# A change to a kernel

A Trainium2 kernel in raw Bass. Each change is traced through the code before it is run; then its result is given, and at the end why.

## The inputs

From the reference program:

~~~python
D_MODEL = 1024
BATCH = 1
SEQ = 1024
DEPTH = 1
BRANCH_WIDTH = D_MODEL // 2
N_BRANCHES = 3
GM_CHUNK = 128
GM_GROUPS = 8
GM_GROUP_DIM = BRANCH_WIDTH // GM_GROUPS
DN_HEADS = 4
DN_HEAD_DIM = BRANCH_WIDTH // DN_HEADS
DN_CHUNK = 64
CONV_WIDTH = 4
SB_HEADS = 8
SB_HEAD_DIM = BRANCH_WIDTH // SB_HEADS
SB_BLOCK = 128
D_FF = 4 * D_MODEL
NORM_EPS = 1e-6
PROJ_SIZES = (BRANCH_WIDTH, BRANCH_WIDTH, BRANCH_WIDTH, BRANCH_WIDTH, BRANCH_WIDTH, BRANCH_WIDTH, DN_HEADS, DN_HEADS, BRANCH_WIDTH, BRANCH_WIDTH, BRANCH_WIDTH, N_BRANCHES * D_MODEL)
P_IN = 9 * BRANCH_WIDTH + 2 * DN_HEADS + N_BRANCHES * D_MODEL
kernel_name = "hybrid_gated_gmlp_deltanet_stickbreaking"
_drawn_inputs = setup_inputs
def setup_inputs(seed: int = 0) -> dict:
    key = jax.random.key(seed)
    ks = jax.random.split(key, 16)
    f32 = jnp.float32
    nrm = lambda k, shp: jax.random.normal(k, shp, f32)
    x = nrm(ks[0], (BATCH, SEQ, D_MODEL))
    norm_g = 1.0 + 0.05 * nrm(ks[1], (DEPTH, 4, D_MODEL))
    w_in = nrm(ks[2], (DEPTH, D_MODEL, P_IN)) * D_MODEL ** -0.5
    b_in = 0.01 * nrm(ks[3], (DEPTH, P_IN))
    sgu_ln_g = 1.0 + 0.05 * nrm(ks[4], (DEPTH, BRANCH_WIDTH))
    sgu_ln_b = 0.01 * nrm(ks[5], (DEPTH, BRANCH_WIDTH))
    w_spatial = nrm(ks[6], (DEPTH, GM_GROUPS, GM_CHUNK, GM_CHUNK)) * GM_CHUNK ** -0.5
    b_spatial = 1.0 + 0.05 * nrm(ks[7], (DEPTH, GM_GROUPS, GM_CHUNK))
    conv_w = nrm(ks[8], (DEPTH, CONV_WIDTH, 3 * BRANCH_WIDTH)) * CONV_WIDTH ** -0.5
    a_log = jnp.log(jax.random.uniform(ks[9], (DEPTH, DN_HEADS), f32, 1.0, 16.0))
    dt = jnp.exp(jax.random.uniform(ks[10], (DEPTH, DN_HEADS), f32, float(np.log(1e-3)), float(np.log(1e-1))))
    dt_bias = dt + jnp.log(-jnp.expm1(-dt))
    dn_norm_g = 1.0 + 0.05 * nrm(ks[11], (DEPTH, DN_HEAD_DIM))
    w_branch = nrm(ks[12], (DEPTH, N_BRANCHES, BRANCH_WIDTH, D_MODEL)) * BRANCH_WIDTH ** -0.5
    w_out = nrm(ks[13], (DEPTH, D_MODEL, D_MODEL)) * D_MODEL ** -0.5
    w_ff1 = nrm(ks[14], (DEPTH, D_MODEL, D_FF)) * D_MODEL ** -0.5
    w_ff2 = nrm(ks[15], (DEPTH, D_FF, D_MODEL)) * D_FF ** -0.5
    return {"x": x, "norm_g": norm_g, "w_in": w_in, "b_in": b_in,
            "sgu_ln_g": sgu_ln_g, "sgu_ln_b": sgu_ln_b, "w_spatial": w_spatial, "b_spatial": b_spatial,
            "conv_w": conv_w, "a_log": a_log, "dt_bias": dt_bias, "dn_norm_g": dn_norm_g,
            "w_branch": w_branch, "w_out": w_out, "w_ff1": w_ff1, "w_ff2": w_ff2}
def setup_inputs(seed=0):
    import zlib
    import numpy as np
    out = dict(_drawn_inputs(seed))
    spreads = {}
    factors = {'b_in': 4.605, 'sgu_ln_g': 4.056, 'sgu_ln_b': 8.0, 'b_spatial': 2.834, 'dn_norm_g': 2.815}
    for name, (base, spread) in spreads.items():
        noise = np.random.default_rng([zlib.crc32(name.encode()), seed]).standard_normal(out[name].shape)
        drawn = base * np.exp(spread * noise) if base else spread * noise
        out[name] = jnp.asarray(drawn.astype(out[name].dtype))
    for name, factor in factors.items():
        out[name] = (out[name] * factor).astype(out[name].dtype)
    return out
~~~

## The kernel

This version passes the check below. Parts that the changes do not touch are left out, as marked.

~~~python
import concourse.bass as bass
from concourse import mybir
from contextlib import ExitStack
import numpy as np
P = 128
D = 1024
S = 1024
KT = D // P
HALF = 512
BW = 512
EPS = 1e-6
NCH = S // P
# ... lines 13 to 23 left out
N_PAIRS = 72
# ... lines 25 to 46 left out
def hybrid_decoder_layer(nc, xT, w_stream, w_bd, w_spT, cols_in, consts_in, outT):
# ... lines 48 to 60 left out
    with top:
# ... lines 62 to 64 left out
        ones = sb("ones", [P, P])
# ... lines 66 to 68 left out
        w_raw = [sb(f"w_raw{s}", [P, KT * P]) for s in range(2)]
        w_hi = [sb(f"w_hi{s}", [P, KT, P], f32r) for s in range(2)]
        w_lo = [sb(f"w_lo{s}", [P, KT, P], f32r) for s in range(2)]
# ... lines 72 to 83 left out
        with scope[0]:
            x_sb = sb("x_sb", [P, KT, S])
        scope[0] = ExitStack()
        with scope[0]:
# ... lines 88 to 92 left out
            f_raw = [sb(f"f_raw{s}", [P, KT * P]) for s in range(2)]
# ... lines 94 to 158 left out
        fw_hi = [act_hi[:, s, :].rearrange("p (k c) -> p k c", k=KT) for s in range(2)]
        fw_lo = [act_lo[:, s, :].rearrange("p (k c) -> p k c", k=KT) for s in range(2)]
# ... lines 161 to 192 left out
        c_bank = bank("cumsum")
# ... lines 194 to 198 left out
        raw_loaded = [sem(f"raw_loaded{s}") for s in range(2)]
        hi_ready = [sem(f"hi_ready{s}") for s in range(2)]
        lo_ready = [sem(f"lo_ready{s}") for s in range(2)]
        blk_done = [sem(f"blk_done{s}") for s in range(2)]
        half_ready = sem("half_ready")
        bank_read = [sem(f"bank_read{s}") for s in range(2)]
        stored = [sem(f"stored{s}") for s in range(2)]
# ... lines 206 to 209 left out
        x_hi, x_lo, x_sq, x_sum = sem("x_hi"), sem("x_lo"), sem("x_sq"), sem("x_sum")
        x_ss, x_ln, x_root = sem("x_ss"), sem("x_ln"), sem("x_root")
        ht_sum, ht_ready, ht_hi, ht_lo = sem("ht_sum"), sem("ht_ready"), sem("ht_hi"), sem("ht_lo")
        x_in = [sem(f"x_in{r}") for r in range(8)]
        gw_load, gu_load = sem("gw_load"), sem("gu_load")
# ... lines 215 to 219 left out
        dn_taken = [sem(f"dn_taken{g}") for g in range(2)]
# ... lines 221 to 224 left out
        dn_root, dn_oroot, dn_yst = sem("dn_root"), sem("dn_oroot"), sem("dn_yst")
# ... lines 226 to 230 left out
        turned, at_read, av_done, av_read, masks_set = (
            sem(n) for n in ("turned", "at_read", "av_done", "av_read", "masks_set"))
        y_stored = [sem(f"y_stored{T}") for T in range(2)]
        g_load = [sem(f"g_load{r}") for r in range(2)]
        g_added, g_total, g_means, g_less, g_squared, g_sqadd, g_ln, g_root = (
            sem(n) for n in ("g_added", "g_total", "g_means", "g_less", "g_squared", "g_sqadd", "g_ln", "g_root"))
        g_scaled, g_normed, g_turned, g_vtr, g_mixed, g_bias, g_out = (
            sem(n) for n in ("g_scaled", "g_normed", "g_turned", "g_vtr", "g_mixed", "g_bias", "g_out"))
        g_masked = sem("g_masked")
        y1_ld, yc_ld = [sem(f"y1_ld{r}") for r in range(2)], [sem(f"yc_ld{k}") for k in range(4)]
        y1_hr, ya_hr, yc_hr = sem("y1_hr"), sem("ya_hr"), sem("yc_hr")
# ... lines 242 to 247 stand in the diff
        o_sq, o_added, o_total, o_ln, o_root = (sem(n) for n in ("o_sq", "o_added", "o_total", "o_ln", "o_root"))
        c_scaled, x1_ready, c_squared, c_added, c_hi, c_lo = (
            sem(n) for n in ("c_scaled", "x1_ready", "c_squared", "c_added", "c_hi", "c_lo"))
        c_total, c_ln, c_root = sem("c_total"), sem("c_ln"), sem("c_root")
        f_sqr, f_hr, f_lr = sem("f_sqr"), sem("f_hr"), sem("f_lr")
# ... lines 253 to 256 left out
        def settle(eng):
            eng.sem_inc(apart, 1)
        def end_phase(eng, k):
            eng.drain().then_inc(phase, 1)
# ... lines 261 to 281 stand in the diff
            t = slice(HALF * hf, HALF * hf + HALF)
            nc.tensor.matmul(g_bank[hf][:], w_hi[s][:, k, :], a_hi[:, k, t], start=(k == 0), stop=False)
            nc.tensor.matmul(g_bank[hf][:], w_hi[s][:, k, :], a_lo[:, k, t], start=False, stop=False)
            last = nc.tensor.matmul(g_bank[hf][:], w_lo[s][:, k, :], a_hi[:, k, t], start=False, stop=(k == KT - 1))
            if k == KT - 1:
                last.then_inc(half_ready if hf == 0 else blk_done[s], 1)
        def product_half(pe, n, s, hf, a_hi, a_lo, fills, ready=None):
            pe.wait_ge(bank_read[hf], 1 + fills)
# ... lines 290 to 298 left out
        def scale_projection(dve, n, s, hf):
            wait_half(dve, n, s, hf, 2 * n + s)
            if hf == 0:
                dve.wait_ge(stored[s], 1 + 16 * n)
            settle(dve)
            t = slice(HALF * hf, HALF * hf + HALF)
            nc.vector.tensor_tensor(stage[s][:, t], g_bank[hf][:], rstd0[:, t], ALU.mult).then_inc(bank_read[hf], 1)
        def finish_projection(act, n, s, hf):
            act.wait_ge(bank_read[hf], 1 + 2 * n + s + 1)
            settle(act)
            t = slice(HALF * hf, HALF * hf + HALF)
# ... lines 310 to 312 left out
        def take_projection(act, n, s, hf, func, shift=0):
            wait_half(act, n, s, hf, 2 * n + s)
            if hf == 0:
                act.wait_ge(stored[s], 1 + 16 * n)
            settle(act)
            nc.scalar.activation(stage[s][:, HALF * hf:HALF * hf + HALF], g_bank[hf][:], func,
                                 bias=cols[:, ds(V_BIN + 2 * (n + shift) + s, 1)]).then_inc(bank_read[hf], 1)
        def store_projection(sp, n, s, early=False, shift=0):
            if early:
                sp.wait_ge(staged[s], 2 * n + 2)
            else:
                sp.wait_ge(bank_read[0], 1 + 2 * n + s + 1)
                sp.wait_ge(bank_read[1], 1 + 2 * n + s + 1)
            sp.dma_start(pT[2 * (n + shift) + s], stage[s][:]).then_inc(stored[s], 16)
        def exp_ln_tables():
            nc.scalar.preload_act_table_set("natural_log_exp_and_others")
        def sp_block(sp, n, s, early=False):
# ... lines 330 to 343 left out
        def split_y1_hi(act, k):
            act.wait_ge(y1_ld[k // 2], 16)
            nc.scalar.activation(y1_hi[:, k, :], y1_lo[:, k, :].bitcast(f32), ACT.Copy).then_inc(y1_hr, 1)
        def split_y1_lo(dve, k):
            dve.wait_ge(y1_hr, k + 1)
            nc.vector.tensor_tensor(y1_lo[:, k, :], y1_lo[:, k, :].bitcast(f32), y1_hi[:, k, :].bitcast(f32), ALU.subtract).then_inc(y_lr[0], 1)
        def split_ya_hi(act, k):
            act.wait_ge(g_out, k + 1)
            nc.scalar.activation(ya_hi[:, k, :], g_y[k % 2][:], ACT.Copy).then_inc(ya_hr, 1)
        def split_ya_lo(dve, k):
            dve.wait_ge(ya_hr, k + 1)
            nc.vector.tensor_tensor(ya_lo[:, k, :], g_y[k % 2][:], ya_hi[:, k, :].bitcast(f32), ALU.subtract).then_inc(y_lr[1], 1)
        def split_yc_hi(act, k):
            act.wait_ge(yc_ld[k], 16)
            nc.scalar.activation(yc_hi[:, k, :], yc_lo[:, k, :].bitcast(f32), ACT.Copy).then_inc(yc_hr, 1)
        def split_yc_lo(dve, k):
            dve.wait_ge(yc_hr, k + 1)
            nc.vector.tensor_tensor(yc_lo[:, k, :], yc_lo[:, k, :].bitcast(f32), yc_hi[:, k, :].bitcast(f32), ALU.subtract).then_inc(y_lr[2], 1)
# ... lines 362 to 380 left out
        def pe_beside(pe, b):
            for step in b.steps():
# ... lines 383 to 385 left out
                if k == 0:
                    pe.wait_ge(bank_read[hf], 1 + 2 * n + s)
# ... lines 388 to 406 left out
        NBK = len(BLOCKS)
# ... lines 408 to 438 left out
        for X in range(4 * NBK):
            near = [block_of(v % NBK)[3] / HALF for v in range(X, X + LEAD + 1) if v < 4 * NBK]
            w = 0.8 + 4.0 * sum(near) / len(near)
            first = 0.0 if X % NBK else 1.6
            AT_SLOTS += [first, w - first]
        AT_SLOTS += [0.0, 2.0]
        FILLS_OUT = 2 * PAIR_OUT + 12
# ... lines 446 to 451 stand in the diff
        def half_of(hf):
            return slice(HALF * hf, HALF * hf + HALF)
        def half_pass(n0):
            return [(b, n0 + b // 2, b % 2) for b in range(8)]
        def half_product(pe, n, s, hf, a_hi, a_lo, fills, ready=None):
            pe.wait_ge(lo_ready[s], n + 1)
            pe.wait_ge(bank_read[s], 1 + fills)
            t = half_of(hf)
            for k in range(KT):
                if ready is not None:
                    pe.wait_ge(*ready(k))
                nc.tensor.matmul(g_bank[s][:], w_hi[s][:, k, :], a_hi[:, k, t], start=(k == 0), stop=False)
                nc.tensor.matmul(g_bank[s][:], w_hi[s][:, k, :], a_lo[:, k, t], start=False, stop=False)
                last = nc.tensor.matmul(g_bank[s][:], w_lo[s][:, k, :], a_hi[:, k, t], start=False, stop=(k == KT - 1))
            last.then_inc(blk_done[s], 1)
        def total_of(pe, hf, squares, added, total):
            pe.wait_ge(*added)
            nc.tensor.matmul(d_bank[hf][:], ones[:], squares[:, half_of(hf)], start=True, stop=True).then_inc(total, 1)
# ... lines 470 to 472 left out
            act.wait_ge(ln, hf + 1)
            nc.scalar.activation(out[:, half_of(hf)], out[:, half_of(hf)], ACT.Exp, scale=-0.5).then_inc(root, 1)
        block = top.enter_context(nc.Block())
# ... lines 476 to 488 stand in the diff
            for s in range(2):
                load_weights(sp, 1, s)
            sp.dma_start(wbd[:], w_bd).then_inc(loaded, 16)
# ... lines 492 to 500 left out
            for n in range(N_PRE, N_SB):
                for s in range(2):
                    sp_block(sp, n, s)
                if n == N_PRE:
                    sp.wait_ge(stored[0], 1 + 16 * (n + 1))
# ... lines 506 to 510 left out
            for s in range(2):
                sp.wait_ge(stored[s], 1 + 16 * N_SB)
# ... lines 513 to 515 left out
            def store_y(i, T):
                sp.wait_ge(av_read, 2 + 8 * i + (4 if T else 8))
                sp.dma_start(yT[8 + i, :, half_of(T)], a_y[:, half_of(T)]).then_inc(y_stored[T], 16)
# ... lines 519 to 535 left out
            for T in range(2):
                sp.wait_ge(y_stored[T], 1 + 16 * 4)
            for s in range(2):
                sp.wait_ge(stored[s], 1 + 16 * PAIR_DN)
# ... lines 540 to 545 left out
            def load_v(r):
                sp.dma_start(g_v[:, 2 * r:2 * r + 2, :], pT[ROW_V[r]:ROW_V[r] + 2].rearrange("k p s -> p k s")).then_inc(g_load[r], 16)
            def store_head(h):
                sp.wait_ge(dn_out, 2 * h + 2)
                sp.dma_start(yT[4 + h], d_o).then_inc(dn_yst, 16)
# ... lines 551 to 555 left out
            for i in range(4):
                for b in range(6):
                    n, s = PAIR_DN + 3 * i + b // 2, b % 2
                    load_weights(sp, n + 1, s, back=-dn_shift(n + 1))
                    if b == 4 and i < 3:
# ... lines 561 to 563 left out
                        for g in range(2):
                            sp.wait_ge(dn_taken[g], 1 + dn_use(i, DN_STAGES.index(f"y{N_LEV - 1}")))
# ... lines 566 to 580 left out
            sp.dma_start(g_w[:], w_spT).then_inc(gw_load, 16)
            for b in range(7):
# ... lines 583 to 587 left out
                if b == 1:
                    sp.wait_ge(dn_yst, 1 + 64)
# ... lines 590 to 605 left out
            for i in range(2):
                for q in range(6):
# ... lines 608 to 610 left out
                    for r in range(4):
                        if (i, q) != (0, 0) or r >= 2:
                            sp.wait_ge(bank_read[r % 2], 1 + 2 * PAIR_BR + 12 * i + 2 * q + r // 2)
# ... lines 614 to 618 left out
            def load_x(r):
                hf, q = divmod(r, 4)
                t = half_of(hf)
                sp.dma_start(x_fin[:, 2 * q:2 * q + 2, t], xT[2 * q:2 * q + 2, :, t].rearrange("k p s -> p k s")).then_inc(x_ld[r], 16)
# ... lines 623 to 629 left out
            sp.wait_ge(ml_ready, 1 + KT)
# ... lines 631 to 651 left out
        def _(act):
            exp_ln_tables()
            act.wait_ge(g_loaded, 16)
            def root0(hf):
                t = slice(HALF * hf, HALF * hf + HALF)
                act.wait_ge(x_ss, hf + 1)
                nc.scalar.activation(rstd0[:, t], d_bank[hf][:], ACT.Ln, scale=1.0 / D, bias=eps).then_inc(x_ln, 1)
                act.wait_ge(x_ln, hf + 1)
                nc.scalar.activation(rstd0[:, t], rstd0[:, t], ACT.Exp, scale=-0.5).then_inc(x_root, 1)
# ... lines 661 to 670 stand in the diff
                        c = 7 * hf + k - 1
                        if c >= 2:
                            act.wait_ge(x_sum, c - 1)
                        nc.scalar.activation(sq0[c % 2][:], x_sb[:, k, t], ACT.Square).then_inc(x_sq, 1)
                    if hf and k in (4, 5):
                        split_hi(act, 1, k - 4, free=True)
            act.wait_ge(ones_set, 2)
            root0(0)
            root0(1)
            act.wait_ge(loaded, 32)
            nc.scalar.activation(wbd_parts[:], ident[:, None, :].broadcast_to([P, KT, P]), ACT.Copy, scale=0.0).then_inc(wbd_zero, 1)
            act.wait_ge(wbd_zero, 1)
            nc.scalar.activation(wbd_parts[:, :, 0:8], wbd[:], ACT.Copy).then_inc(small, 1)
            def normal_upper(k):
                act.wait_ge(ht_ready, k + 1)
                nc.scalar.activation(act_hi[:, k, :], h_t[k % 2][:], ACT.Copy).then_inc(ht_hi, 1)
# ... lines 687 to 689 left out
            for n in range(1, N_PRE):
                for s in range(2):
                    for hf in range(2):
                        finish_projection(act, n, s, hf)
                        if hf:
                            split_hi(act, n + 1, s)
# ... lines 696 to 727 left out
            def take_turned(Y):
# ... lines 729 to 731 left out
                if X >= 1:
                    act.wait_ge(av_done, X)
                nc.scalar.activation(a_AT[u][X % 2][:, 0:n], d_bank[u][:, 0:n], ACT.Copy).then_inc(at_read, 1)
            for X in range(-LEAD, 4 * NBK + 1):
# ... lines 736 to 738 left out
                if X % NBK == 0 and X < 4 * NBK:
                    i = X // NBK
                    for hf in range(2):
                        act.wait_ge(at_vt, 2 * i + hf + 1)
                        act.wait_ge(av_done, 1 + X)
                        nc.scalar.activation(a_v[:, 4 * hf:4 * hf + 4, :], d_bank[hf][:].rearrange("p (n c) -> p n c", c=P),
                                             ACT.Copy).then_inc(at_v, 1)
# ... lines 746 to 762 left out
            def inverse_root(out, use, scale, done):
                for g in range(2):
                    act.wait_ge(dn_prod[g], use)
                    nc.scalar.activation(out[:, HALF * g:HALF * g + HALF], d_bank[g][:], ACT.Ln, scale=scale, bias=eps).then_inc(dn_taken[g], 1)
                for g in range(2):
                    act.wait_ge(dn_taken[g], 1 + use)
# ... lines 769 to 844 left out
            for b in range(4):
                for hf in range(2):
# ... lines 847 to 849 left out
                    nc.scalar.activation(g_vt[:, 4 * hf:4 * hf + 4, :], z_bank[hf][:].rearrange("p (n c) -> p n c", c=P), ACT.Copy).then_inc(g_vtr, 1)
# ... lines 851 to 859 left out
            for i in range(2):
                for q in range(6):
                    n, s = PAIR_BR + 3 * i + q // 2, q % 2
                    for r in range(4):
# ... lines 864 to 866 left out
                        if (i, q) == (0, 1):
                            if r == 0:
                                for v in range(2):
                                    act.wait_ge(stored[v], 1 + 16 * PAIR_BR)
                            split_yc_hi(act, r)
                    split_hi(act, n + 1, s)
                    if q % 3 == 2:
                        for dd in range(2):
# ... lines 875 to 877 left out
                            nc.scalar.activation(tile_of(act_hi, d), m_acc[:, dd, :], ACT.Copy).then_inc(mh_ready, 1)
            exp_ln_tables()
            def take_x1(hf, k):
# ... lines 881 to 886 left out
                nc.scalar.activation(act_hi[:, k, t], mixed[:, k, t], ACT.Copy, scale=cols[:, V_NORM + 16 + k:V_NORM + 17 + k]).then_inc(c_hi, 1)
                act.dma_start(x1T[k, :, t], mixed[:, k, t]).then_inc(x1_st[hf], 16)
            for hf in range(2):
                t = half_of(hf)
                for b, n, s in half_pass(PAIR_OUT + 4 * hf):
                    fill = FILLS_OUT + n - PAIR_OUT
                    act.wait_ge(blk_done[s], n + 1)
                    nc.scalar.activation(mixed[:, b, t], g_bank[s][:], ACT.Copy).then_inc(bank_read[s], 1)
                    split_hi(act, n + 1, s)
                    act.wait_ge(bank_read[s], 1 + fill + 1)
# ... lines 897 to 904 left out
            def ff_upper(blk, hf, slot, count, reads):
                t = half_of(hf)
                act.wait_ge(bank_read[slot], reads)
                nc.scalar.activation(f_t[slot][:], f_t[slot][:], ACT.Square).then_inc(f_sqr, 1)
                act.wait_ge(f_sqr, count + 1)
                nc.scalar.activation(tile_of(f_hi, blk)[:, t], f_t[slot][:], ACT.Copy).then_inc(f_hr, 1)
            for hf in range(2):
# ... lines 912 to 921 left out
                for b, n, s in half_pass(PAIR_FF + 8 * hf + 4):
                    split_hi(act, n + 1, s)
# ... lines 924 to 926 left out
            def ff1(g):
                with act.Fori(0, 4) as i:
                    for s in range(2):
# ... lines 930 to 932 left out
                        split_hi(act, n + 1, s)
            with act.Fori(1, 3) as g:
                ff1(g)
                with act.Fori(0, 4) as i:
                    for s in range(2):
                        split_hi(act, PAIR_FULL - 4 + 8 * g + i + 1, s)
            ff1(3)
            for hf in range(2):
                t = half_of(hf)
                for b, n, s in half_pass(PAIR_LAST + 4 * hf):
                    if n + 1 < N_TURNS:
                        split_hi(act, n + 1, s)
                    act.wait_ge(bank_read[s], 1 + FILLS_LAST + n - PAIR_LAST + 1)
# ... lines 946 to 948 left out
                    if hf and b == 0:
                        inverse_norm(act, 0, root_out, e_total, e_ln, e_root)
            inverse_norm(act, 1, root_out, e_total, e_ln, e_root)
# ... lines 952 to 957 stand in the diff
                nc.tensor.matmul(d_bank[hf][:], ones[:], sum0[:, t], start=True, stop=True).then_inc(x_ss, 1)
            first_banks = (g_bank, z_bank)
            for hf in range(2):
                pe.wait_ge(bank_read[hf], 1)
                t = slice(HALF * hf, HALF * hf + HALF)
                for k in range(KT):
# ... lines 964 to 970 stand in the diff
                        nc.tensor.matmul(o, fw_hi[s][:, k, :], pre_hi[:, k, t], start=(k == 0), stop=False)
                        if s == 0:
# ... lines 973 to 979 stand in the diff
                sum0_product(hf)
            for s in range(2):
                for hf in range(2):
                    pe.wait_ge(bank_read[hf], 1 + 2 + s)
# ... lines 984 to 990 left out
            for hf in range(2):
                t = slice(HALF * hf, HALF * hf + HALF)
# ... lines 993 to 999 left out
            for n in range(NCH):
                for part in range(2):
                    last = nc.tensor.matmul(c_bank[:, 8 * n:8 * n + 8], bdT[:, P * n:P * n + P], ident[0:16, 8 * part:8 * part + 8],
                                            start=(part == 0), stop=(part == 1))
# ... lines 1004 to 1009 left out
            for r, t in enumerate((bd_gc, bd_beta)):
                last = nc.tensor.transpose(c_bank[0:4 * NCH, P * r:P * r + P], t[:].rearrange("p h n -> p (h n)"), ident)
# ... lines 1012 to 1027 left out
            def turn_values(i):
                pe.wait_ge(vT_loaded, 16 * i + 16)
                pe.wait_ge(at_read, 1 + NST * i)
# ... lines 1031 to 1034 left out
            def turn(Y):
# ... lines 1036 to 1040 left out
                else:
                    pe.wait_ge(at_read, 1 + Y - 1)
# ... lines 1043 to 1045 left out
            def weighted_values(X):
                i, x = divmod(X, NBK)
                blk, p, s0, n, off = block_of(x)
                pe.wait_ge(at_read, 1 + 2 * X + 2)
# ... lines 1050 to 1056 left out
                last.then_inc(av_done, 1)
# ... lines 1058 to 1075 left out
            def squares_sum(g, sq, use):
                pe.wait_ge(dn_taken[g], use)
                nc.tensor.matmul(d_bank[g][:], ones[:], sq[:, HALF * g:HALF * g + HALF], start=True, stop=True).then_inc(dn_prod[g], 1)
# ... lines 1079 to 1084 left out
            for i in range(4):
                for x, name in enumerate(DN_STAGES):
                    for g in range(2):
                        pe.wait_ge(dn_taken[g], dn_use(i, x))
# ... lines 1089 to 1119 left out
                for n in range(NCH):
                    o = (z_bank[1] if n < 4 else c_bank)[:, P * (n % 4):P * (n % 4) + P]
                    if n == 1:
                        pe.wait_ge(dn_q, 2 * i + 2)
                        for g in range(2):
                            pe.wait_ge(dn_taken[g], 1 + dn_use(i, NDS - 1))
# ... lines 1126 to 1152 left out
            def channel_sums(of):
                for hf in range(2):
                    nc.tensor.matmul(d_bank[hf][:], ones[:], of[:, HALF * hf:HALF * hf + HALF], start=True, stop=True).then_inc(g_total, 1)
            pe.wait_ge(g_added, 3)
            channel_sums(g_sum)
            pe_beside(pe, b8)
            pe_beside(pe, b8)
# ... lines 1160 to 1166 stand in the diff
                    pe.wait_ge(g_vtr, 2 * b)
                for hf in range(2):
                    for m in range(4):
# ... lines 1170 to 1183 left out
            for i in range(2):
                for q in range(6):
                    n, s = PAIR_BR + 3 * i + q // 2, q % 2
                    pe.wait_ge(lo_ready[s], n + 1)
                    for r in range(4):
                        dd, hf = divmod(r, 2)
                        t = slice(HALF * hf, HALF * hf + HALF)
                        pe.wait_ge(bank_read[hf], 1 + 2 * PAIR_BR + 12 * i + 2 * q + dd)
                        for k in range(4):
# ... lines 1193 to 1195 left out
                            nc.tensor.matmul(g_bank[hf][:], w_hi[s][:, kk, :], y_upper[:, t], start=(k == 0), stop=False)
                            nc.tensor.matmul(g_bank[hf][:], w_hi[s][:, kk, :], y_lower[:, t], start=False, stop=False)
                            last = nc.tensor.matmul(g_bank[hf][:], w_lo[s][:, kk, :], y_upper[:, t], start=False, stop=(k == 3))
                        last.then_inc(half_ready if r < 3 else blk_done[s], 1)
            for hf in range(2):
                for b, n, s in half_pass(PAIR_OUT + 4 * hf):
                    first = (hf, b) == (0, 0)
# ... lines 1203 to 1206 left out
            for hf in range(2):
# ... lines 1208 to 1214 left out
                for b, n, s in half_pass(PAIR_FF + 8 * hf + 4):
                    half_product(pe, n, s, hf, f_hi, f_lo, FILLS_OUT + n - PAIR_OUT,
                                 ready=(lambda k: (f_lr, 1 + 8 * hf + k + 1)) if b == 0 else None)
            def full_block(n, s, a_hi, a_lo, ready=None):
                for hf in range(2):
                    pe.wait_ge(bank_read[hf], 1 + FILLS_FULL + 2 * (n - PAIR_FULL) + s)
# ... lines 1221 to 1232 left out
            with pe.Fori(1, 3) as g:
                ff1(g)
                ff2(g, lambda hf, k: (f_lr, 1 + 16 * g + 2 * k + hf + 1))
            ff1(3)
            for hf in range(2):
                for b, n, s in half_pass(PAIR_LAST + 4 * hf):
                    half_product(pe, n, s, hf, f_hi, f_lo, FILLS_LAST + n - PAIR_LAST,
                                 ready=(lambda k: (f_lr, 1 + 48 + 2 * k + hf + 1)) if b == 0 else None)
                    if hf and b == 0:
                        total_of(pe, 0, sum_sq, (e_added, 1 + 8), e_total)
            total_of(pe, 1, sum_sq, (e_added, 1 + 16), e_total)
        @block.vector
        def _(dve):
# ... lines 1246 to 1259 stand in the diff
            dve.wait_ge(cols_loaded, 16)
            def scale_first(hf, s):
                t = slice(HALF * hf, HALF * hf + HALF)
# ... lines 1263 to 1268 left out
                nc.vector.tensor_tensor(stage[s][:, t], (g_bank if s == 0 else z_bank)[hf][:], rstd0[:, t], ALU.mult).then_inc(bank_read[hf], 1)
            for hf in range(2):
                split_lo(dve, 1, hf)
# ... lines 1272 to 1275 left out
            nc.vector.tensor_tensor(wbd_parts[:, :, 8:16], wbd[:], wbd_parts[:, :, 0:8].bitcast(f32), ALU.subtract).then_inc(small, 1)
            def normal_lower(k):
                dve.wait_ge(ht_hi, k + 1)
                nc.vector.tensor_tensor(act_lo[:, k, :], h_t[k % 2][:], act_hi[:, k, :].bitcast(f32), ALU.subtract).then_inc(ht_lo, 1)
# ... lines 1280 to 1325 left out
            nc.vector.tensor_copy(bd_rows[:], c_bank[0:4 * NCH, 0:2 * P].rearrange("p (r c) -> p r c", c=P)).then_inc(small, 1)
# ... lines 1327 to 1330 left out
            nc.vector.tensor_tensor(a_past[:], lo_incl, ident, ALU.subtract).then_inc(masks_set, 1)
# ... lines 1332 to 1448 left out
            for i in range(4):
                nxt = i < 3
                for x, name in enumerate(DN_STAGES):
                    for g in range(2):
# ... lines 1453 to 1456 left out
                        if name == "gram":
                            nc.vector.tensor_tensor(d_at[:, c, :], p3, d_at[:, c, :], ALU.mult).then_inc(dn_taken[g], 1)
                            if g and i:
                                finish_head(i - 1)
                        elif name == "qk":
                            nc.vector.tensor_tensor(d_qk[:, c, :], p3, d_dt[:, c, :], ALU.mult).then_inc(dn_taken[g], 1)
                        elif name == "kT":
                            nc.vector.tensor_tensor(d_kb[:, c, :], p3, per_row(bd_egc, i, c), ALU.mult)
                            nc.vector.tensor_tensor(d_kt[:, c, :], p3, d_tail[:, c, None].broadcast_to([P, 4, P]), ALU.mult).then_inc(dn_taken[g], 1)
                        elif name == "vT":
                            nc.vector.tensor_tensor(d_vb[:, c, :], p3, per_row(bd_beta, i, c), ALU.mult).then_inc(dn_taken[g], 1)
                            dve.wait_ge(dn_taken[g], 1 + dn_use(i, 0))
                            chained(nc.vector.tensor_tensor(d_TT[:, c, :], d_at[:, c, :], mask(consts[:, C_LEV, :]), ALU.mult))
                            nc.vector.scalar_tensor_tensor(d_TT[:, c, :], d_TT[:, c, :], -1.0, mask(ident), ALU.mult, ALU.add).then_inc(dn_tt[g], 1)
                        if name[0] == "y":
                            nc.vector.tensor_tensor(d_TT[:, c, :], d_TT[:, c, :], p3, ALU.subtract).then_inc(dn_taken[g], 1)
# ... lines 1473 to 1501 left out
                if nxt:
                    scale_q(i + 1)
                    strict_part(i + 1)
# ... lines 1505 to 1513 stand in the diff
            dve_beside(dve, b8)
            for hf in range(2):
                dve.wait_ge(g_total, hf + 1)
                nc.vector.tensor_scalar(g_mean[:, HALF * hf:HALF * hf + HALF], d_bank[hf][:], 1.0 / BW, None, ALU.mult).then_inc(g_means, 1)
            dve.wait_ge(g_means, 2)
            dve.wait_ge(dn_yst, 1 + 64)
            def less_mean(b):
                nc.vector.tensor_tensor(g_v[:, b, :], g_v[:, b, :], g_mean[:], ALU.subtract).then_inc(g_less, 1)
# ... lines 1522 to 1534 left out
            def normal(b):
                n = g_n[b % 2]
                if b >= 2:
                    dve.wait_ge(g_turned, 2 * b - 2)
# ... lines 1539 to 1545 stand in the diff
            for b in range(4):
                if b:
                    split_ya_lo(dve, b - 1)
                dve_beside(dve, b8)
# ... lines 1550 to 1554 left out
                for hf in range(2):
                    t = slice(HALF * hf, HALF * hf + HALF)
# ... lines 1557 to 1565 left out
            for i in range(2):
                for q in range(6):
                    n, s = PAIR_BR + 3 * i + q // 2, q % 2
                    for r in range(4):
# ... lines 1570 to 1577 left out
                        first = q % 3 == 0
                        added = 16 * i + 8 * (q // 3) + 4 * (q % 3 - 1) + r
                        if first:
                            dve.wait_ge(ml_ready, 1 + 4 * i + 2 * (q // 3))
                        else:
                            dve.wait_ge(m_added, added)
                        nc.vector.tensor_tensor(acc if first else m_t[:], g_bank[hf][:], gate[hf][:], ALU.mult).then_inc(bank_read[hf], 1)
                        if not first:
                            dve.wait_ge(bank_read[hf], 1 + 2 * PAIR_BR + uses + 1)
# ... lines 1587 to 1590 left out
                    if q % 3 == 2:
                        for dd in range(2):
                            d = 4 * i + 2 * (q // 3) + dd
                            dve.wait_ge(mh_ready, d + 1)
                            nc.vector.tensor_tensor(tile_of(act_lo, d), m_acc[:, dd, :], tile_of(act_hi, d).bitcast(f32), ALU.subtract).then_inc(ml_ready, 1)
            dve.wait_ge(ml_ready, 1 + KT)
# ... lines 1597 to 1607 left out
            def split_x1(hf, k):
# ... lines 1609 to 1614 left out
                nc.vector.scalar_tensor_tensor(act_lo[:, k, t], mixed[:, k, t], cols[:, V_NORM + 16 + k:V_NORM + 17 + k], act_hi[:, k, t].bitcast(f32),
                                               ALU.mult, ALU.subtract).then_inc(c_lo, 1)
# ... lines 1617 to 1633 left out
            def ff_root(hf, slot, count):
                dve.wait_ge(f_lr, count)
                nc.vector.scalar_tensor_tensor(f_t[slot][:], g_bank[slot][:], 0.0, root_x1[:, half_of(hf)], ALU.max, ALU.mult).then_inc(bank_read[slot], 1)
            def ff_lower(blk, hf, slot, count):
                t = half_of(hf)
                dve.wait_ge(f_hr, count + 1)
                nc.vector.tensor_tensor(tile_of(f_lo, blk)[:, t], f_t[slot][:], tile_of(f_hi, blk)[:, t].bitcast(f32), ALU.subtract).then_inc(f_lr, 1)
            for hf in range(2):
# ... lines 1642 to 1650 left out
                for b, n, s in half_pass(PAIR_FF + 8 * hf + 4):
# ... lines 1652 to 1656 left out
                    nc.vector.tensor_copy(mixed[:, b, half_of(hf)], g_bank[s][:]).then_inc(bank_read[s], 1)
                    split_lo(dve, n + 1, s)
            def add_pair(n, i):
                for s in range(2):
                    for hf in range(2):
                        acc = tile_of(mixed, 2 * i + s)[:, half_of(hf)]
                        wait_half(dve, n, s, hf, HALVES_FULL + 2 * (n - PAIR_FULL) + s)
                        nc.vector.tensor_tensor(acc, acc, g_bank[hf][:], ALU.add).then_inc(bank_read[hf], 1)
# ... lines 1665 to 1689 left out
            for hf in range(2):
                t = half_of(hf)
                for b, n, s in half_pass(PAIR_LAST + 4 * hf):
                    acc = mixed[:, b, t]
                    dve.wait_ge(blk_done[s], n + 1)
                    nc.vector.tensor_tensor(acc, acc, g_bank[s][:], ALU.add).then_inc(bank_read[s], 1)
# ... lines 1696 to 1713 left out
        def _(pool):
            nc.gpsimd.memset(ones[:], 1.0).then_inc(ones_set, 1)
# ... lines 1716 to 1718 left out
            for i in range(4):
                for lev in range(1, N_LEV):
                    for g in range(2):
                        c = slice(4 * g, 4 * g + 4)
                        if lev == 1:
                            pool.wait_ge(dn_taken[g], 1 + dn_use(i, DN_STAGES.index("gram")))
# ... lines 1725 to 1728 left out
                    if lev == 1:
                        for g in range(2):
                            c = slice(4 * g, 4 * g + 4)
                            q3 = d_q[:, HALF * g:HALF * g + HALF].rearrange("p (n c) -> p n c", c=P)
# ... lines 1733 to 1739 stand in the diff
    import concourse.bacc as bacc
    from concourse.bass_utils import run_bass_kernel_spmd as run
    f = lambda a: np.asarray(a)
# ... lines 1743 to 1761 left out
    w_stream = np.ascontiguousarray(np.concatenate(stream).reshape(N_PAIRS, 2, P, KT * P))
# ... lines 1763 to 1792 left out
~~~

## The check

Each version is built for the chip and then run in the instruction-level simulator with its race detector on. The run must end, and the outputs must be finite and agree with the reference within bounds. A version can fail by a data race, a semaphore race, a deadlock, NaN or inf, wrong values, a read of memory that it has not written, or a refusal by the build. The simulator fills memory that was never written with NaN and refuses most reads of bytes that still belong to an earlier tile. The race detector takes semaphore waits and drains, with what follows from them, as order. Queue order serves between TensorE's matmuls and transposes, except in the row-tile case below; on another engine it does not order a compute instruction's write after an earlier compute instruction's read, whatever the distance. It also counts as data races, when nothing orders them, two engines on one PSUM bank and 32-partition quadrant, reads included; two matmuls from different row tiles of one tiling mode into one bank and quadrant; and two Pool instructions in which different Q7 cores both read or both write the same 16 partitions, the cores being counted from each operand's start partition. A wait on an engine's compute instruction covers its earlier compute instructions. Most reads of SBUF or PSUM bytes last written under another tensor's name are refused, padding included.

## Change 1, to the kernel above

~~~diff
--- before.py
+++ after.py
@@ -242,6 +242,7 @@
         y_lr = [sem(n) for n in ("y1_lr", "ya_lr", "yc_lr")]
         gate_ld = [sem(f"gate_ld{s}") for s in range(2)]
         gate_sig = [sem(f"gate_sig{s}") for s in range(2)]
+        first_raw, x_first, first_up, first_low = g_load, gw_load, g_masked, g_root
         m_added, mh_ready, ml_ready = sem("m_added"), sem("mh_ready"), sem("ml_ready")
         x_ld = x1_back = x_in
         x1_st = [sem(f"x1_st{h}") for h in range(2)]
@@ -261,21 +262,29 @@
             eng.wait_ge(phase, 5 * k)
         def leave_phase(pe):
             pe.drain().then_inc(phase, 1)
-        def load_weights(sp, n, s, first=False, back=0):
-            if not first:
-                sp.wait_ge(lo_ready[s], n)
-            sp.dma_start((f_raw if first else w_raw)[s][:], w_stream[n - back, s]).then_inc(raw_loaded[s], 16)
-        def split_hi(act, n, s, first=False, free=False):
+        def load_weights(sp, n, s, back=0):
+            sp.wait_ge(lo_ready[s], n)
+            sp.dma_start(w_raw[s][:], w_stream[n - back, s]).then_inc(raw_loaded[s], 16)
+        def split_hi(act, n, s, free=False):
             act.wait_ge(raw_loaded[s], 16 * n + 16)
-            if not (first or free):
+            if not free:
                 act.wait_ge(blk_done[s], n)
-            raw, hi = (f_raw, fw_hi) if first else (w_raw, w_hi)
-            nc.scalar.activation(hi[s][:], raw[s][:].rearrange("p (k c) -> p k c", k=KT), ACT.Copy).then_inc(hi_ready[s], 1)
-        def split_lo(dve, n, s, first=False):
+            nc.scalar.activation(w_hi[s][:], w_raw[s][:].rearrange("p (k c) -> p k c", k=KT), ACT.Copy).then_inc(hi_ready[s], 1)
+        def split_lo(dve, n, s):
             dve.wait_ge(hi_ready[s], n + 1)
-            raw, hi, lo = (f_raw, fw_hi, fw_lo) if first else (w_raw, w_hi, w_lo)
-            nc.vector.tensor_tensor(lo[s][:], raw[s][:].rearrange("p (k c) -> p k c", k=KT),
-                                    hi[s][:].bitcast(f32), ALU.subtract).then_inc(lo_ready[s], 1)
+            nc.vector.tensor_tensor(w_lo[s][:], w_raw[s][:].rearrange("p (k c) -> p k c", k=KT),
+                                    w_hi[s][:].bitcast(f32), ALU.subtract).then_inc(lo_ready[s], 1)
+        def first_piece(t, part):
+            return t[:, HALF * part:HALF * part + HALF].rearrange("p (k c) -> p k c", c=P)
+        def first_hi(act, s, part):
+            act.wait_ge((first_raw, raw_loaded)[part][s], 16)
+            nc.scalar.activation(fw_hi[s][:, 4 * part:4 * part + 4, :], first_piece(f_raw[s], part), ACT.Copy).then_inc(
+                hi_ready[s] if part else first_up, 1)
+        def first_lo(dve, s, part):
+            dve.wait_ge(*((hi_ready[s], 1) if part else (first_up, s + 1)))
+            k = slice(4 * part, 4 * part + 4)
+            nc.vector.tensor_tensor(fw_lo[s][:, k, :], first_piece(f_raw[s], part), fw_hi[s][:, k, :].bitcast(f32),
+                                    ALU.subtract).then_inc(lo_ready[s] if part else first_low, 1)
         def product_step(pe, n, s, hf, k, a_hi, a_lo):
             if hf == 0 and k == 0:
                 pe.wait_ge(lo_ready[s], n + 1)
@@ -446,6 +455,7 @@
         FILLS_FULL = FILLS_OUT + PAIR_FULL - PAIR_OUT
         FILLS_LAST = FILLS_FULL + 2 * (PAIR_LAST - PAIR_FULL)
         HALVES_FULL = 2 * PAIR_OUT + 24
+        WARM = 12
         TILES_AT = [[], [0], [1, 2], [3], [4], [5], [6], [7]]
         TILES_FF1 = [[], [], [0], [], [1], [], [2], []]
         TILES_FF2 = [[3], [4], [5], [6], [7], [], [], []]
@@ -476,13 +486,22 @@
         @block.sync
         def _(sp):
             sp.dma_start(cols[:, 0:V_LNG], cols_in[:, 0:V_LNG]).then_inc(g_loaded, 16)
-            for r in range(8):
+            for one in bank_read:
+                sp.sem_inc(one, 1)
+            def load_first(s, part):
+                c = slice(HALF * part, HALF * part + HALF)
+                sp.dma_start(f_raw[s][:, c], w_stream[0, s][:, c]).then_inc((first_raw, raw_loaded)[part][s], 16)
+            load_first(0, 0)
+            sp.dma_start(x_sb[:, 0, 0:HALF], xT[0, :, 0:HALF]).then_inc(x_first, 16)
+            load_first(1, 0)
+            sp.dma_start(x_sb[:, 1, 0:HALF], xT[1, :, 0:HALF]).then_inc(x_in[0], 16)
+            for r in range(1, 8):
                 hf, q = divmod(r, 4)
                 t = slice(HALF * hf, HALF * hf + HALF)
-                if r in (0, 1):
-                    load_weights(sp, 0, r, first=True)
+                if r < 3:
+                    load_first(r - 1, 1)
                 sp.dma_start(x_sb[:, 2 * q:2 * q + 2, t], xT[2 * q:2 * q + 2, :, t].rearrange("k p s -> p k s")).then_inc(x_in[r], 16)
-            for one in (*bank_read, *stored, dn_yst, *dn_taken, *y_stored, at_read, av_done, ml_ready, f_lr):
+            for one in (*stored, dn_yst, *dn_taken, *y_stored, at_read, av_done, ml_ready, f_lr):
                 sp.sem_inc(one, 1)
             sp.sem_inc(av_read, 2)
             sp.dma_start(cols[:, V_LNG:], cols_in[:, V_LNG:]).then_inc(cols_loaded, 16)
@@ -661,10 +680,15 @@
             for hf in range(2):
                 t = slice(HALF * hf, HALF * hf + HALF)
                 for k in range(KT):
-                    if hf == 0 and k in (0, 1):
-                        split_hi(act, 0, k, first=True)
-                    act.wait_ge(x_in[4 * hf + k // 2], 16)
+                    if hf == 0 and k in (0, 2, 3):
+                        first_hi(act, max(0, k - 2), 1 if k else 0)
+                    if (hf, k) == (0, 0):
+                        act.wait_ge(x_first, 16)
+                    else:
+                        act.wait_ge(x_in[4 * hf + k // 2], 16)
                     nc.scalar.activation(pre_hi[:, k, t], x_sb[:, k, t], ACT.Copy, scale=cols[:, V_NORM + k:V_NORM + k + 1]).then_inc(x_hi, 1)
+                    if (hf, k) == (0, 0):
+                        first_hi(act, 1, 0)
                     if k == 0:
                         nc.scalar.activation(sum0[:, t], x_sb[:, k, t], ACT.Square).then_inc(x_sq, 1)
                     else:
@@ -952,6 +976,8 @@
         @block.tensor
         def _(pe):
             pe.wait_ge(ones_set, 1)
+            for n in range(WARM):
+                nc.tensor.matmul(c_bank[:, 0:P], ones[:], ones[:], start=True, stop=True)
             def sum0_product(hf):
                 t = slice(HALF * hf, HALF * hf + HALF)
                 pe.wait_ge(x_sum, 7 * hf + 7)
@@ -964,7 +990,9 @@
                     for s in range(2):
                         first = hf == 0 and k == 0
                         if first:
-                            pe.wait_ge(hi_ready[s], 1)
+                            pe.wait_ge(first_up, s + 1)
+                        if (hf, k) == (0, 4):
+                            pe.wait_ge(lo_ready[s], 1)
                         if s == 0:
                             pe.wait_ge(x_hi, KT * hf + k + 1)
                         o = first_banks[s][hf][:]
@@ -973,7 +1001,7 @@
                             pe.wait_ge(x_lo, KT * hf + k + 1)
                         nc.tensor.matmul(o, fw_hi[s][:, k, :], pre_lo[:, k, t], start=False, stop=False)
                         if first:
-                            pe.wait_ge(lo_ready[s], 1)
+                            pe.wait_ge(first_low, s + 1)
                         last = nc.tensor.matmul(o, fw_lo[s][:, k, :], pre_hi[:, k, t], start=False, stop=(k == KT - 1))
                         if k == KT - 1:
                             last.then_inc(half_ready if hf == 0 else blk_done[s], 1)
@@ -1160,7 +1188,7 @@
             pe.wait_ge(g_sqadd, 3)
             channel_sums(g_ssq)
             pe_beside(pe, b8)
-            pe.wait_ge(g_masked, 1)
+            pe.wait_ge(g_masked, 3)
             for b in range(4):
                 pe.wait_ge(g_normed, b + 1)
                 if b:
@@ -1246,14 +1274,16 @@
             for hf in range(2):
                 t = slice(HALF * hf, HALF * hf + HALF)
                 for k in range(KT):
-                    if hf == 0 and k in (0, 1):
-                        split_lo(dve, 0, k, first=True)
+                    if hf == 0 and k in (0, 2, 3):
+                        first_lo(dve, max(0, k - 2), 1 if k else 0)
                     dve.wait_ge(x_hi, KT * hf + k + 1)
-                    dve.wait_ge(x_sq, KT * hf + k + 1)
                     nc.vector.scalar_tensor_tensor(pre_lo[:, k, t], x_sb[:, k, t], cols[:, V_NORM + k:V_NORM + k + 1], pre_hi[:, k, t].bitcast(f32),
                                                    ALU.mult, ALU.subtract).then_inc(x_lo, 1)
+                    if (hf, k) == (0, 0):
+                        first_lo(dve, 1, 0)
                     if k:
                         c = 7 * hf + k - 1
+                        dve.wait_ge(x_sq, KT * hf + k + 1)
                         if k >= 2:
                             dve.wait_ge(x_sum, c)
                         nc.vector.tensor_tensor(sum0[:, t], sum0[:, t], sq0[c % 2][:], ALU.add).then_inc(x_sum, 1)
@@ -1505,9 +1535,9 @@
             finish_head(3)
             end_phase(dve, 3)
             b8 = Beside(PAIR_SG, SG_SLOTS, (ACT.Identity,) * 4)
-            dve.wait_ge(g_load[0], 16)
+            dve.wait_ge(g_load[0], 32)
             nc.vector.tensor_tensor(g_sum[:], g_v[:, 0, :], g_v[:, 1, :], ALU.add).then_inc(g_added, 1)
-            dve.wait_ge(g_load[1], 16)
+            dve.wait_ge(g_load[1], 32)
             for b in range(2, 4):
                 dve.wait_ge(g_added, b - 1)
                 nc.vector.tensor_tensor(g_sum[:], g_sum[:], g_v[:, b, :], ALU.add).then_inc(g_added, 1)
@@ -1539,7 +1569,7 @@
                 nc.vector.scalar_tensor_tensor(n[:], g_v[:, b, :], cols[:, V_LNG + b:V_LNG + b + 1], g_rstd[:], ALU.mult, ALU.mult).then_inc(g_scaled, 1)
                 dve.wait_ge(g_scaled, b + 1)
                 nc.vector.tensor_scalar(n[:], n[:], cols[:, V_LNB + b:V_LNB + b + 1], None, ALU.add).then_inc(g_normed, 1)
-            dve.wait_ge(g_root, 1)
+            dve.wait_ge(g_root, 3)
             normal(0)
             dve_beside(dve, b8)
             dve.wait_ge(gu_load, 32)
@@ -1733,7 +1763,7 @@
                             pool.wait_ge(dn_prod[g], dn_use(i, DN_STAGES.index("qk")))
                             nc.gpsimd.tensor_tensor(q3, q3, d_eg[:, c, :], ALU.mult).then_inc(dn_q, 1)
             end_phase(pool, 3)
-            pool.wait_ge(gw_load, 16)
+            pool.wait_ge(gw_load, 32)
             nc.gpsimd.tensor_tensor(g_w[:], g_w[:], up_incl[:, None, :].broadcast_to([P, 8, P]), ALU.mult).then_inc(g_masked, 1)
 def kernel(x, norm_g, w_in, b_in, sgu_ln_g, sgu_ln_b, w_spatial, b_spatial, conv_w, a_log, dt_bias, dn_norm_g,
            w_branch, w_out, w_ff1, w_ff2):
~~~

### Trace

1. Hunks in order.
   - Line 242: `first_raw, x_first, first_up, first_low = g_load, gw_load, g_masked, g_root`. Later-phase semaphores get an early use.
   - Line 261: `load_weights`, `split_hi`, `split_lo` lose `first`. `first_piece`, `first_hi`, `first_lo` handle `f_raw`, `fw_hi`, `fw_lo` in halves of four k tiles.
   - Line 446: `WARM = 12`.
   - Sync: `bank_read` increments move to the front; pair 0 loads become four DMAs; x tiles 0 and 1 of the first half become two DMAs.
   - Scalar: `first_hi` at k = 0 (twice), 2 and 3; the wait for x tile 0 becomes `x_first`.
   - Tensor: 12 matmuls into `c_bank[:, 0:P]`; first-pass waits change to `first_up`, `first_low`, and `lo_ready` at k = 4.
   - Vector: `first_lo` at k = 0 (twice), 2 and 3; the `x_sq` wait moves under `if k:`.
   - Later waits rise: `g_masked` 1 to 3, `g_load` 16 to 32, `g_root` 1 to 3, `gw_load` 16 to 32.

2. Aliased DMA counts. `load_first(0, 0)` adds 16 to `g_load[0]`, `load_first(1, 0)` adds 16 to `g_load[1]`, and the DMA of x tile 0 adds 16 to `gw_load`. ScalarE waits for 16 on each. Later `load_v(r)` adds 16 to `g_load[r]` and the `g_w` DMA adds 16 to `gw_load`, so 32 is the correct new wait. Could two DMAs in flight mix their increments on one semaphore? The Trainium skill's DMA page warns that this lets a count pass before the data has landed. The second users come much later on the sync queue, behind waits such as `stored[s], 1 + 16 * N_SB`. Those counts need projections that come after pair 0 was consumed, hence after ScalarE met the 16. The two uses are far apart and ordered.

3. Aliased compute counts. ScalarE raises `g_masked` to 1 with `first_hi(0, 0)` and to 2 with `first_hi(1, 0)`; part 1 raises `hi_ready[s]` instead. The Pool instruction on `g_w` makes it 3, and PE waits for 3. VectorE raises `g_root` to 2 through the two part-0 `first_lo` calls. The `g_root` wait was 1 and is now 3, consistent with one later increment; the incrementing line itself is left out. Can the later increment meet an early wait? Pool's comes after `end_phase(pool, 3)`, and the early waits are in the first pass, whose results all later phases need. The old 1 plus 2 equals each new constant.

4. `raw_loaded`, `hi_ready`, `lo_ready` for pair 0. Part 1 adds 16 to `raw_loaded[s]`, 1 to `hi_ready[s]` and 1 to `lo_ready[s]`, the same totals as before. `load_weights(sp, 1, s)` waits `lo_ready[s]` at 1, so its 16 cannot satisfy ScalarE's wait for the first 16: `lo_ready` needs `hi_ready`, which needs that wait. For pair 1, `split_hi` waits for 32 and `split_lo` for `hi_ready` 2. The later protocol is unchanged.

5. Shapes. `f_raw[s]` is `[P, 1024]`. `first_piece(t, 0)` is columns 0 to 511 seen as `[P, 4, 128]`, part 1 columns 512 to 1023. `fw_hi[s][:, 0:4, :]` and `[:, 4:8, :]` have the same shape, still written as f32r by ScalarE, as `fw_lo` is by VectorE. DMA `w_stream[0, s][:, c]` is `[P, 512]` on both sides, and `xT[0, :, 0:HALF]` is `[P, 512]` into `x_sb[:, 0, 0:HALF]`. All are legal SBUF operands, and both halves of each row are written.

6. x tiles. Is some x tile of the first half left unloaded, now that the loop starts at r = 1? Tile 0 is loaded under `x_first` and tile 1 under `x_in[0]`; r = 1..7 cover tiles 2..7 of half 0 and all of half 1. ScalarE at (0, 0) waits `x_first` 16, at (0, 1) `x_in[0]` 16, at (0, 2) `x_in[1]`. `x_in[0]` still receives exactly 16, so its alias `x_ld` counts as before.

7. Queues and deadlock, first half.
   - SP issues all these loads without a wait.
   - ScalarE, k = 0: `first_hi(0,0)`, `pre_hi` 0 (`x_hi` 1), `first_hi(1,0)`, square (`x_sq` 1). k = 1: `pre_hi`, square. k = 2: `first_hi(0,1)`. k = 3: `first_hi(1,1)`, and the square with c = 2 needs `x_sum` 1.
   - VectorE, k = 0: `first_lo(0,0)` on `first_up` 1, `pre_lo` on `x_hi` 1, `first_lo(1,0)` on `first_up` 2. k = 1: add with `x_sq` 2, giving `x_sum` 1. k = 2: `first_lo(0,1)` on `hi_ready[0]`. k = 3: `first_lo(1,1)` on `hi_ready[1]`.
   
   Does a cycle arise at k = 3? ScalarE needs `x_sum` 1, which VectorE gives at k = 1 without anything from ScalarE's k = 2. At k = 4 (c = 3) ScalarE needs `x_sum` 2 from VectorE's k = 2, which wants only `hi_ready[0]` from ScalarE's k = 2. At k = 5 it needs `x_sum` 3, after `hi_ready[1]` from k = 3. At k = 7 the same lag holds. No cycle.

8. The removed `x_sq` wait. At k = 0 VectorE only reads `x_sb`, `cols` and `pre_hi`, all behind `x_hi`; `cols` is reached through ScalarE's `g_loaded` wait. The square into `sum0` at k = 0 meets VectorE first in the add at k = 1, which waits `x_sq` at KT*hf + 2 and so covers the square before it. The second half uses 8 + 2 = 10. `sq0` reuse still rests on `x_sum`. Ordered.

9. PE reads. At (0, 0), s = 0: `first_up` 1 and `x_hi` 1, then `x_lo` 1, then `first_low` 1 before `fw_lo`. s = 1: `first_up` 2 and `first_low` 2. For k = 1..3 only part 0 is read. At k = 4 PE waits `lo_ready[s]` 1 before the first read of `fw_hi[s][:, 4, :]`; that VectorE increment follows its `hi_ready[s]` wait, so both `fw_hi` and `fw_lo` part 1 are covered. It is asked for each s separately. The second half needs nothing more.

10. Later overwrite of `act_hi`, `act_lo` and `f_raw` storage. Can a part-0 reader be left behind? PE waits `first_low` 2 and both `lo_ready`, so VectorE's reads of `fw_hi` and `f_raw`, and ScalarE's through `first_up` and `hi_ready`, all precede `half_ready` and `blk_done`. Reuse that hangs on the finished product therefore covers them, as with the removed whole-tile waits.

11. WARM. The 12 matmuls wait `ones_set` 1, so `ones` is written. They write `c_bank[:, 0:P]`, 512 bytes in one bank, with `start=True`; no printed line reads it before the matmuls on `bdT`. Those come later on the same queue with `start=(part == 0)`, and the skill's PSUM page says `first_mm` overwrites what a matmul names. Is another engine in that bank at the time? VectorE's printed `c_bank` read feeds `bd_rows`, after PE's later writes; the first pass uses `g_bank`, `z_bank` and `d_bank`. All twelve use the full array, so there is no row-tile clash.

12. `bank_read` moved forward. PE waits 1 on each before the first product of its half. VectorE's first increment in `scale_first` follows that product, hence follows SP's increment. `wait_ge(bank_read[hf], 1)` cannot be met by another increment. The other starters keep their order on the queue.

13. Weighing. No fault was found. The riskiest new access is PE's read of `fw_hi` and `fw_lo` part 1, closed by `pe.wait_ge(lo_ready[s], 1)` at (0, 4). Next are the reused semaphores, closed by the raised waits of 32 and 3. What remains is an unprinted wait on `g_load` or `g_root` still holding its old constant. The forecast is a pass.

Verdict before the run: it passes the check (chance of passing: 91 in 100).

### Result

The version read memory that it had not written, or went out of bounds.

~~~text
RuntimeError: Attempt to read data for sbuf tensor x_sb (id: 25) accessed memory that's potentially conflicting with
  - pre_lo (line 58, 
~~~

## Trying a fix

The message refuses a read of `x_sb` (id 25) whose bytes conflict with `pre_lo`; "line 58," stands with `pre_lo`, and the text is cut there. The scope of `x_sb` closes before the next opens, so `pre_lo` likely lies in the same bytes, element on element; its allocation is left out. At k = 0 ScalarE raises `x_hi`, runs `first_hi(act, 1, 0)` and only then squares `x_sb`. VectorE now writes `pre_lo` on `x_hi` alone, so the square may come after it. Moving `x_sq` under `if k:` set this off, and step 8 missed the overwrite. The same slip holds at every k in both halves. The repair must order each square before its `pre_lo` write: the old wait goes back there, also covering the add.

~~~diff
--- before.py
+++ after.py
@@ -1278,4 +1278,5 @@
                         first_lo(dve, max(0, k - 2), 1 if k else 0)
                     dve.wait_ge(x_hi, KT * hf + k + 1)
+                    dve.wait_ge(x_sq, KT * hf + k + 1)
                     nc.vector.scalar_tensor_tensor(pre_lo[:, k, t], x_sb[:, k, t], cols[:, V_NORM + k:V_NORM + k + 1], pre_hi[:, k, t].bitcast(f32),
                                                    ALU.mult, ALU.subtract).then_inc(x_lo, 1)
@@ -1284,5 +1285,4 @@
                     if k:
                         c = 7 * hf + k - 1
-                        dve.wait_ge(x_sq, KT * hf + k + 1)
                         if k >= 2:
                             dve.wait_ge(x_sum, c)
~~~

Each `pre_lo` write now follows both ScalarE reads of its `x_sb` piece, and the add keeps its order. No count changes. A cycle does not arise: the square at k needs at most the add at k - 2 of its half, or earlier adds, while VectorE at k needs only ScalarE's work up to k. The square at k = 0 follows `first_hi(act, 1, 0)`, which waits only for a load. The main remaining risk is a fault in the reused semaphores hidden behind this one. Chance of passing: 88 in 100.

The patched version passed the check.

The pass bears the cause out: with each square ordered before the `pre_lo` write at the same k, the read of `x_sb` is no longer refused. It does not show that every k needs the wait, and the patched version was not run on a chip. "element on element" was a guess at left-out allocations, which the pass leaves unproven. The patch cures the fault. It gives up the earlier `pre_lo`, the part of the change that let VectorE go ahead of the square, and keeps the rest.

## Why change 1 failed

The check's rule decides: most reads of bytes last written under another tensor's name are refused, the Square's read of `x_sb` among them. Before the change the `x_sq` wait directly ahead of the `pre_lo` write kept the square's read of `x_sb` before that write.

A chip could be harmed: the Trainium skill's architecture page says engines run independently unless a semaphore orders them. Where the two tensors share bytes, the Square could take the residual, which goes on into `sum0`, and `rstd0` would then be wrong (not run).

The trace in hindsight. Step 8 went wrong: "At k = 0 VectorE only reads `x_sb`, `cols` and `pre_hi`, all behind `x_hi`" lists the reads and ignores what the write of `pre_lo` might destroy. It looked for what the `x_sq` wait protected only in `sum0` and `sq0`.

Two printed things spoke against that. The scope of `x_sb` closes before the next tensors are allocated, so its bytes are free for reuse while it is still in use. And the kernel before the change waited for `x_sq` at every k, k = 0 included, directly before an instruction that uses no square; a finished read of `x_sb` is what such a wait can give that write.

Step 10 asked about reuse only of `act_hi`, `act_lo` and `f_raw`, never of `x_sb`. Step 13's "No fault was found" falls with step 8, and so does its ranking: the riskiest change was the moved `x_sq` wait, not PE's read of part 1. Step 7's "wants only `hi_ready[0]`" leaves out `x_hi` 3 and `x_sq` 3, which ScalarE's k = 2 also gives, so its answer of no cycle holds. The counts in steps 2 to 6 and 9 stand, and the patched version keeps the aliased semaphores and the warm matmuls.

To carry over. When a change removes or delays a wait before a write, list every reader of the bytes that the write may cover, under any tensor's name, and not just the operands of the writing instruction. A tensor whose allocation scope has already closed may lie in those bytes; each of its remaining reads of those bytes must still be ordered before the write.
